# A change to a kernel

A Trainium2 kernel in raw Bass. Each change is traced through the code before it is run; then its result is given, and at the end why.

## The inputs

From the reference program:

~~~python
D_MODEL = 1024
BATCH = 1
SEQ = 256
DEPTH = 2
HEAD_DIM = 64
N_HEADS = D_MODEL // HEAD_DIM
N_HEADS_A = N_HEADS // 2
N_KV_A = N_HEADS_A // 4
N_HEADS_B = N_HEADS - N_HEADS_A
D_FF = 4 * D_MODEL
GRID_W = 64
AXIAL_THETA = 10000.0
ROPE_THETA = 500000.0
ROPE_DIM = HEAD_DIM // 4
BLOCK_Q = 128
DILATED_PATTERNS = ((128, 1), (512, 4), (2048, 16))
NORM_EPS = 1e-6
NEG_INF = -1e30
QA_W = N_HEADS_A * HEAD_DIM
KVA_W = N_KV_A * HEAD_DIM
QB_W = N_HEADS_B * HEAD_DIM
IN_W = QA_W + 2 * KVA_W + 3 * QB_W
MIX_W = QA_W + QB_W
D_MIX = D_MODEL
A_HEADS = (3 * D_MIX) // (8 * HEAD_DIM)
A_WIDTH = A_HEADS * HEAD_DIM
IDX_HEADS = 4
IDX_DIM = HEAD_DIM
DSA_TOPK_MAX = 256
B_HEADS = D_MIX // (4 * HEAD_DIM)
B_QK_DIM = HEAD_DIM // 2
B_WIDTH = B_HEADS * HEAD_DIM
SUBLN_EPS = 1e-5
C_HEADS = A_HEADS
C_WIDTH = C_HEADS * HEAD_DIM
MOBA_BLOCK = 256
MOBA_TOPK = 3
ROPE_FRACTION = 4
MAX_POS_OFFSET = 1024
Q_BLOCK = 128
MOBA_Q_BLOCK = 32
D_FF_2 = 2816
N_EXPERTS = 8
TOP_K_EXPERTS = 2
def setup_inputs(seed=0):
    out = dict(first_inputs(seed))
    for name, value in second_inputs(seed + 1).items():
        if name != "x":
            out[name + "_2"] = value
    return out
def setup_inputs(seed=0):
    import zlib
    import numpy as np
    out = dict(_drawn_inputs(seed))
    spreads = {}
    factors = {'q_norm': 4.516,
     'k_norm': 4.526,
     'out_norm_a': 2.868,
     'out_norm_b': 3.338,
     'diff_lambda_2': 8.0,
     'diff_subln_2': 8.0,
     'b_ada_2': 2.916,
     'g_attn_2': 8.0,
     'g_ffn_2': 7.713,
     'g_final_2': 5.496}
    for name, (base, spread) in spreads.items():
        noise = np.random.default_rng([zlib.crc32(name.encode()), seed]).standard_normal(out[name].shape)
        drawn = base * np.exp(spread * noise) if base else spread * noise
        out[name] = __import__('jax').numpy.asarray(drawn.astype(out[name].dtype))
    for name, factor in factors.items():
        out[name] = (out[name] * factor).astype(out[name].dtype)
    return out
~~~

## The kernel

This version passes the check below. Parts that the changes do not touch are left out, as marked.

~~~python
from contextlib import ExitStack
import itertools
import numpy as np
import concourse.bass as bass
from concourse import mybir
F32 = mybir.dt.float32
F32R = mybir.dt.float32r
I32 = mybir.dt.int32
ALU = mybir.AluOpType
ACT = mybir.ActivationFunctionType
AX = mybir.AxisListType
P = 128
# ... lines 13 to 59 left out
for _name, _w in (("ident", P), ("ones", P), ("before", P), ("iota", P), ("dilated", TT * SEQ), ("causal", TT * SEQ),
# ... lines 61 to 77 left out
def constants():
# ... lines 79 to 85 left out
    put("ident", np.eye(P))
# ... lines 87 to 155 left out
def build(nc, A, out):
    ctx = ExitStack()
    with ctx:
# ... lines 159 to 195 left out
        ident, ones, before, iota = k_("ident"), k_("ones"), k_("before"), k_("iota")
# ... lines 197 to 216 left out
        bank = [ctx.enter_context(nc.psum_tensor(f"bank{i}", [P, COL], F32)) for i in range(8)]
# ... lines 218 to 248 left out
        ada_used, ada_t, ada_e, gate_out = sem("ada_used"), sem("ada_t"), sem("ada_e"), sem("gate_out")
# ... lines 250 to 418 left out
        def _(sp):
# ... lines 420 to 436 left out
            def tile(parts):
                prev = ring.before_raw()
                t, s, _, _ = ring.next()
# ... lines 440 to 580 left out
        def _(pool):
# ... lines 582 to 677 left out
        def _(dve):
# ... lines 679 to 688 left out
            def lo(n=TILE):
                t, s, q, _ = ring.next()
                dve.wait_ge(hi_done, t + 1)
                dve.tensor_tensor(w_lo[:, q, 0:n], raw(s)[:, 0:n], w_hi[:, q, 0:n].bitcast(F32), ALU.subtract).then_inc(lo_dve, 1)
            def pool_tiles(n):
                for _ in range(n):
# ... lines 695 to 1280 left out
                    link(dve.tensor_tensor(cmp[:, 1], cmp[:, 1], k_("earlier", NE, NE), ALU.mult))
# ... lines 1282 to 1380 left out
        def _(act):
# ... lines 1382 to 1646 left out
                        square_halves()
                elif l < MOE:
                    def step(j, more):
                        up = 2 if isinstance(j, int) and j == 0 else 3 * j + 1
                        if more:
                            hi()
                        act.wait_ge(w_used, FREE_SPLIT + ring.start + up)
                        for t in range(TT):
                            act.activation(scr(X_ACT + t * F_GATED, F_GATED), bank[t][:, 0:F_GATED], ACT.Silu).then_inc(act_done, 1)
                        if more:
                            hi()
                        hi()
                        for t in range(TT):
                            hid_high_part(ub + j * TT, t, 2, bank[2 + t])
                    step(0, True)
                    with act.Fori(0, J - 2) as j:
                        ring.enter(j, 3)
                        step(j + 1, True)
                    ring.leave(J - 2)
                    step(J - 1, False)
                    ub += J * TT
                    first_tiles()
                else:
                    lg, nm, ex = rt[:, 0], rt[:, 2], rt[:, 3]
                    act.wait_ge(hr_t, 1)
                    for t in range(TT):
                        for c in range(2):
                            act.activation(h[:, t, c * COL:(c + 1) * COL], bank[2 * t + c][:, :], ACT.Copy).then_inc(hr_done, 1)
                    act.wait_ge(sel_done, 1)
                    for t in range(TT):
                        act.activation(ex[:, t, :], lg[:, t, :], ACT.Exp, bias=nm[:, t, 0:1]).then_inc(rex_done, 1)
                    def listed_rows(p, n):
                        act.wait_ge(gt_t, n + 1)
                        act.activation(listed_at[p], bank[6][:, 0:TT * P], ACT.Copy).then_inc(gt_e, 1)
                        for b in range(2):
                            act.activation(hT_hi[:, listed(p, b), :], by_two(bank[4 + b][:, :]), ACT.Copy).then_inc(gh_done, 1)
                    def output(n, used):
                        act.wait_ge(w_used, FREE_SPLIT + used)
                        if not (isinstance(n, int) and n == 0):
                            act.wait_ge(st_done, n)
                        for c in range(2):
                            act.activation(ye_hi[:, c * COL:(c + 1) * COL], bank[2 + c][:, :], ACT.Copy
                                           ).then_inc(ye_done, 1)
                    def experts(t0, loads0, n0):
                        def body(i, p, n, first, last):
                            expert_ring(ring, i, p, t0, loads0)
                            te = t0 + i * (2 * MT) + MT * p
                            def step(j, up, more=True):
                                if more:
                                    hi()
                                act.wait_ge(w_used, FREE_SPLIT + up)
                                act.activation(scr(X_MACT, F_GATED), bank[0][:, 0:F_GATED], ACT.Silu).then_inc(act_done, 1)
                                if more:
                                    hi()
                                hi()
                                hid_high_part(ub + n * MJ + j, 0, 2, bank[1])
                            step(0, te + (2 if first else 1))
                            if not first:
                                output(n - 1, te + 2)
                            step(1, te + 4)
                            if not last:
                                listed_rows((p + 1) % 2, n + 1)
                            expert_steps(act, ring, lambda j: step(j, te + 3 * j + 1, not (last and isinstance(j, int))))
                        listed_rows(0, n0)
                        each_expert(act, n0, body)
                        output(n0 + NE - 1, t0 + NE * MT)
                    experts(t0, loads0, 0)
                    act.wait_ge(flag_done, 1)
                    full = act.value_load(flag[0:1, 0:1], min_val=0, max_val=SEQ)
                    with act.If(full > P):
                        t1, loads1 = expert_after(t0, loads0)
                        ring.t, ring.i, ring.loads = t1, 0, list(loads1)
                        hi()
                        hi()
                        experts(t1, loads1, NE)
            squares()
        @block.tensor
        def _(pe):
            ring = Tiles(POOLED)
            def product(dst, a_hi, a_lo, b_hi, b_lo, start, stop_):
# ... lines 1727 to 1733 stand in the diff
                    for k in range(KC):
                        o = (k % 2) * SEQ + t * P
                        ins = pe.transpose(bank[banks[k // 2]][:, o:o + P], h[:, t, k * P:(k + 1) * P], ident)
                        if t == TT - 1:
                            ins.then_inc(tp_done, 1)
                turned[0] += 1
            xns, turned = [0], [0]
            def turn_half(c, banks):
                for t in range(TT):
                    if turned[0]:
                        pe.wait_ge(xu_done, PARTS * (turned[0] - 1) + TT * c + (TT if c and banks == PT else t + 1))
                    else:
                        pe.wait_ge(x_in, 16)
                    for k in range(KC // 2 * c, KC // 2 * (c + 1)):
                        ins = pe.transpose(turned_at(k, banks)[:, t * P:(t + 1) * P], x[:, t, k * P:(k + 1) * P], ident)
                        if t == TT - 1:
                            ins.then_inc(tp_done, 1)
                turned[0] += c
            def rows_split(k):
                if k % 2 == 0:
                    pe.wait_ge(hl_done, splits_before(turned[0] - 1) + k // 2 + 1)
            def lhs(k, t):
                s = slice(t * P, (t + 1) * P)
                return hT_hi[:, k, s], hT_lo[:, k, s]
            def lhs_mlp(k, t):
                return lhs(mlp_slot(k), t)
            def lhs_listed(k, t):
                s = slice((k % 2) * P, (k % 2 + 1) * P)
                return hT_hi[:, k // 2, s], hT_lo[:, k // 2, s]
            def next_low():
                t_, _, q, _ = ring.next()
                if ring.by_pool(t_):
                    pe.wait_ge(lo_pool, ring.ranked(t_) + 1)
                else:
                    pe.wait_ge(lo_dve, FREE_RAW + ring.ranked(t_) + 1)
                return q
            def rows_of(dst, left, n, k0, nk, first, last, ntt=TT, ready=None):
                q = next_low()
                for k in range(nk):
                    s = slice(k * n, (k + 1) * n)
                    if ready:
                        ready(k0 + k)
                    for t in range(ntt):
                        ins = product(dst[t][:, 0:n], *left(k0 + k, t), w_hi[:, q, s], w_lo[:, q, s],
                                      first and k == 0, last and k == nk - 1)
                ins.then_inc(w_used, 1)
            def up(dst, left, ntt, n, ready=None):
                for a in range(2):
                    rows_of(dst, left, n, 4 * a, 4, a == 0, a == 1, ntt, ready)
            def rows_one(k):
                pe.wait_ge(hl_done, splits_before(turned[0] - 1) + k + 1)
            def down(at, nd, ntt, dst, first, last):
                pe.wait_ge(hidl_done, at + ntt)
                for b in range(nd):
                    q = next_low()
                    for i in range(2):
                        f = 2 * b + i
                        for t in range(ntt):
                            o = slice(t * P, (t + 1) * P)
                            for c in range(2):
                                s = slice(i * D + c * COL, i * D + (c + 1) * COL)
                                ins = product(dst(t, c), hid_hi[:, f, o], hid_lo[:, f, o], w_hi[:, q, s], w_lo[:, q, s],
                                              first and f == 0, last and f == 2 * nd - 1)
                    ins.then_inc(w_used, 1)
            def down_last(at, nd, between):
                pe.wait_ge(hidl_done, at + TT)
                q = [next_low() for _ in range(nd)]
                for c in range(2):
                    for t in range(TT):
                        o = slice(t * P, (t + 1) * P)
                        for f in range(2 * nd):
                            s = slice(f % 2 * D + c * COL, f % 2 * D + (c + 1) * COL)
                            ins = product(bank[(FA, PT)[c][t]][:, :], hid_hi[:, f, o], hid_lo[:, f, o], w_hi[:, q[f // 2], s],
                                          w_lo[:, q[f // 2], s], False, f == 2 * nd - 1)
                        if c and t:
                            ins.then_inc(w_used, nd)
                        else:
                            ins.then_inc(part_done, 1)
                        if c and not t:
                            between()
            def turn_hidden(at, ntt, n, src, width_, dst):
                for t in range(ntt):
                    pe.wait_ge(sq_done, at + t + 1)
                    for f in range(n):
                        ins = pe.transpose(dst[t][:, f * P:(f + 1) * P],
                                           scr(src + t * width_ + f * P, P), ident)
                    ins.then_inc(ht_done, 1)
            pe.wait_ge(c_in, 16)
            def gate_row(l, i, b):
                if b == 0:
                    pe.wait_ge(ada_e, 5 * l + 1)
                o = (2 + 3 * (i // 2)) * D + (i % 2) * COL
                pe.matmul(bank[b][:, :], ones, big[:, o:o + COL], start=True, stop=True).then_inc(ada_t, 1)
            ub = 0
            for l in LAYERS:
                m = l % DEPTH
                U0, NU, T0, Q0 = UNIT0[l], UNITS[l], TILE0[l], TURN0[l]
                evacuated = PGE0[l]
                if l == 0:
                    turn_half(0, ATT_BANKS)
# ... lines 1834 to 1839 stand in the diff
                    for i, b in enumerate(GATE_BANKS):
                        gate_row(l - 1, i, b)
                else:
                    turn_rows(ATT2_BANKS)
                    if l == DEPTH:
                        gate_row(l - 1, 0, 1)
                        gate_row(l - 1, 1, 0)
                def banks_of(two):
                    return [bank[b] for b in two]
                def in_tile(i, to, waits_rows=False):
                    c, n, k0, nk = in_tiles(l)[i]
                    rows_of(banks_of(to), lhs, n, k0, nk, k0 == 0, k0 + nk == KC,
                            ready=(rows_split if l < DEPTH else rows_one) if waits_rows else None)
                def turn_heads(b):
                    to = (TURN_BANK1 if l < DEPTH else TURN_BANK2)[b]
                    for i, (where, c) in enumerate(turn_of(l, b)):
                        for t in range(TT):
                            src = prj[:, t, c:c + P] if where == "prj" else h[:, t, c:c + P]
                            o = i * SEQ + t * P
                            ins = pe.transpose(bank[to][:, o:o + P], src, ident)
                    ins.then_inc(qt_done, 1)
                def chunks_in(n):
                    pe.wait_ge(qte_done, Q0 + n)
                def scores(u):
                    if u:
                        pe.wait_ge(mx_done, 4 * (U0 + u - 1) + 2)
                    q, k = chunks(l, u)
                    for t in range(TT):
                        for s, (base, dims) in enumerate(bases(l, u)):
                            r = slice(base, base + dims)
                            ins = pe.matmul(bank[SC[(2 * u + s) % 3]][:, t * SEQ:(t + 1) * SEQ], qkT[r, q, t * P:(t + 1) * P],
                                            qkT[r, k, :], start=True, stop=True)
                            if t == TT - 1:
                                ins.then_inc(sc_done, 1)
                def turn_scores(u):
                    n0 = 4 * (U0 + u)
                    for s in range(1 if is_diff(l, u) else 2):
                        if s == 0:
                            pe.wait_ge(nrm_done, n0 + (4 if is_diff(l, u) else 2))
                            pe.wait_ge(pta_done, U0 + u)
                        else:
                            pe.wait_ge(nrm_done, n0 + 4)
                            pe.wait_ge(ptb_done, pairs_before(l, u))
                        for k in range(TT):
                            for t in range(TT):
                                o = k * SEQ + t * P
                                ins = pe.transpose(bank[PT[s]][:, o:o + P], sp_set(s, u)[:, t, k * P:(k + 1) * P], ident)
                        ins.then_inc(ptb_t if s else pta_t, 1)
                def values(u):
                    pe.wait_ge(pta_done, U0 + u + 1)
                    vc = v_columns(l, u)
                    if is_diff(l, u):
                        for t in range(TT):
                            for k in range(TT):
                                ins = pe.matmul(bank[OB][:, t * SEQ + HD * u:t * SEQ + HD * (u + 1)],
                                                pt_set(0)[:, k * SEQ + t * P:k * SEQ + (t + 1) * P], prj[:, k, vc[0]:vc[0] + HD],
                                                start=k == 0, stop=k == TT - 1)
                    else:
                        n = pairs_before(l, u)
                        pe.wait_ge(ptb_done, n + 1)
                        if n > PAIR0[l]:
                            pe.wait_ge(yl_done, n)
                        elif l >= DEPTH:
                            pe.wait_ge(yd_copied, m + 1)
                        for k in range(TT):
                            for s in range(2):
                                ins = pe.matmul(bank[OB][HD * s:HD * (s + 1), (u % 2) * SEQ:(u % 2 + 1) * SEQ],
                                                prj[:, k, vc[s]:vc[s] + HD], pt_set(s)[:, k * SEQ:(k + 1) * SEQ],
                                                start=k == 0, stop=k == TT - 1)
                    ins.then_inc(av_done, 1)
                def squares_sum(u0, to):
                    pe.wait_ge(ysq_done, PAIR0[l] + u0 + 4)
                    pe.wait_ge(masks_in, 16)
                    for t in range(TT):
                        for i in range(4):
                            ins = pe.matmul(bank[to][:, t:t + 1], y_square(u0 + i)[:, t * P:(t + 1) * P], ones[:, 0:1],
                                            start=i == 0, stop=i == 3)
                    ins.then_inc(ys_done, 1)
                def out_tile(i, to, first, last):
                    a = OUT_TILES[i][1]
# ... lines 1920 to 1994 left out
                else:
# ... lines 1996 to 2012 left out
                    for n in range(NU + 2):
# ... lines 2014 to 2032 left out
                            in_tile(8, FA)
                        if n == 2:
                            pe.wait_ge(pge_done, evacuated + 5 * TT)
                            in_tile(9, FA)
                            in_tile(10, FA)
                        if n == 3:
                            pe.wait_ge(rope_c_done, m + 1)
                            pe.wait_ge(pge_done, evacuated + 6 * TT)
                            turn_heads(4)
                            turn_heads(5)
                            chunks_in(5)
                            turn_heads(6)
                        if n == 4:
                            chunks_in(7)
                            in_tile(11, FA)
                        if n == 5:
                            in_tile(12, FA)
                        if n == 6:
                            pe.wait_ge(rope_a_done, m + 1)
                            turn_heads(7)
                            turn_heads(8)
                        if n == 7:
                            pe.wait_ge(yd_normed, TT * (m + 1))
                            for c in range(2):
                                for t in range(TT):
                                    o = c * SEQ + t * P
                                    ins = pe.transpose(bank[FA[0]][:, o:o + P], yd[:, t, c * P:(c + 1) * P], ident)
                            ins.then_inc(yd_t, 1)
                        if n == 9:
                            pe.wait_ge(ydl_done, m + 1)
                            pe.wait_ge(yl_done, PAIR0[l] + C2 // 2)
                            out_tile(0, FA, True, False)
                    pe.wait_ge(mx_done, 4 * (U0 + NU))
                    out_tile(1, PT, True, False)
                    pe.wait_ge(yl_done, PAIR0[l] + NU - ND)
                    out_tile(2, FA, False, True)
                    out_last(PT, lambda: None, False)
                if l >= DEPTH:
                    turn_rows(FF2_BANKS)
                    ring.stage(3 if l < MOE else MORE_RAW, 3, 1)
                ring.mark()
                J = steps(l)
                if l < MOE:
                    nd = 2 if l < DEPTH else 1
                    nf, wid = (4, F_UP) if l < DEPTH else (2, F_GATED)
                    a2 = X_ACT2
                    def mlp_rows(k):
                        if k == 0:
                            pe.wait_ge(hl_done, splits_before(turned[0]) + 1)
                        else:
                            if k == 2:
                                turn_half(1, MLP_BANKS)
                            rows_split(k)
                    def sums_at(t, c):
                        return bank[(FA, PT)[c][t]][:, :]
                    def step(j, first=False):
                        ready = None
                        if isinstance(j, int) and j == 0:
                            ready = mlp_rows if l < DEPTH else rows_one
                        up([bank[0], bank[1]], lhs_mlp if l < DEPTH else lhs, TT, COL, ready)
                        if not (isinstance(j, int) and j == 0):
                            down(ub + TT * (j - 1), nd, TT, sums_at, first, False)
                        turn_hidden(ub + TT * j, TT, nf, a2, wid, [bank[2], bank[3]])
                    step(0)
                    step(1, True)
                    with pe.Fori(0, J - 2) as j:
                        ring.enter(j, 2 + nd)
                        step(j + 2)
                    ring.leave(J - 2)
                    down_last(ub + TT * (J - 1), nd, lambda: turn_half(0, ATT_BANKS) if l < DEPTH - 1 else None)
                    ub += TT * J
                    if l < DEPTH:
                        pe.wait_ge(ada_used, NPIECE * 9 * (l + 1))
                        pe.wait_ge(act_done, ub)
                        for i, v in enumerate(COLUMN_VECTORS):
                            for k in range(KC):
                                o = v * D + k * P
                                ins = pe.matmul(bank[0][:, KC * i + k:KC * i + k + 1], big[:, o:o + P], ones[:, 0:1],
                                                start=True, stop=True)
                        ins.then_inc(ada_t, 1)
# ... lines 2113 to 2118 stand in the diff
                                  k == 0, k == KC - 1)
                ins.then_inc(lgt_done, 1)
                for t in range(TT):
                    for k in range(KC):
                        ins = pe.transpose(bank[2 * t + k // 4][:, (k % 4) * P:(k % 4 + 1) * P], htf[:, k, t * P:(t + 1) * P], ident)
                ins.then_inc(hr_t, 1)
                pe.wait_ge(lge_done, 1)
# ... lines 2126 to 2131 stand in the diff
                pe.matmul(bank[5][:, NE:2 * NE], ones, sel[:, 0, :], start=True, stop=False)
                pe.matmul(bank[5][:, NE:2 * NE], before, sel[:, 1, :], start=False, stop=True)
                pe.matmul(bank[5][:, 2 * NE:3 * NE], ones, sel[:, 0, :], start=True, stop=False)
                pe.matmul(bank[5][:, 2 * NE:3 * NE], ones, sel[:, 1, :], start=False, stop=True).then_inc(cnt_done, 1)
                def gather(n):
                    pe.wait_ge(g_done, TT * n + TT)
                    if isinstance(n, int) and n % NE == 0:
                        pe.wait_ge(ma_done, 4 * n + 1)
                    else:
                        pe.wait_ge(ma_done, 4 * n - 3)
                    if not (isinstance(n, int) and n == 0):
                        pe.wait_ge(gt_e, n)
                    for k in range(KC):
                        for t in range(TT):
                            ins = pe.matmul(bank[4 + k // 4][:, (k % 4) * P:(k % 4 + 1) * P], h[:, t, k * P:(k + 1) * P],
                                            scr(X_G + t * P, P), start=t == 0, stop=t == TT - 1)
                    ins.then_inc(ga_done, 1)
                    for t in range(TT):
                        ins = pe.transpose(bank[6][:, t * P:(t + 1) * P], scr(X_G + t * P, P), ident)
                    ins.then_inc(gt_t, 1)
                def scatter(p, n):
                    pe.wait_ge(yel_done, 2 * n + 2)
                    pe.wait_ge(gt_e, n + 1)
                    for t in range(TT):
                        for c in range(2):
                            dst, ones_at = bank[4 + 2 * t + c][:, :], listed_at[p][:, t * P:(t + 1) * P]
                            pe.matmul(dst, ones_at, ye_hi[:, c * COL:(c + 1) * COL], start=True, stop=False)
                            ins = pe.matmul(dst, ones_at, ye_lo[:, c * COL:(c + 1) * COL], start=False, stop=True)
                    ins.then_inc(st_done, 1)
                def sums(n, j, first, last):
                    down(ub + n * MJ + j, 1, 1, lambda t, c: bank[2 + c][:, :], first, last)
                def experts(t0, n0):
                    def body(i, p, n, first, last):
                        ring.t, ring.i, ring.split = t0 + i * (2 * MT) + MT * p - (not first), 0 if first else 2, 3
                        pe.wait_ge(gl_done, 2 * n + 2)
                        def rows_up(j):
                            up([bank[0]], lambda k, t: lhs_listed(k + KC * p, t), 1, COL)
                        def turn(j):
                            turn_hidden(ub + n * MJ + j, 1, 2, X_MACT2, F_GATED, [bank[1]])
                        rows_up(0)
                        if not first:
                            sums(n - 1, MJ - 1, False, True)
                        turn(0)
                        rows_up(1)
                        if not first:
                            scatter(1 - p, n - 1)
                        sums(n, 0, True, False)
                        turn(1)
                        if not last:
                            gather(n + 1)
                        with pe.Fori(0, MJ - 2) as j:
                            ring.enter(j, 3)
                            rows_up(j + 2)
                            sums(n, j + 1, False, False)
                            turn(j + 2)
                        ring.leave(MJ - 2)
                    if n0 == 0:
                        pe.wait_ge(hr_done, 2 * TT)
                    gather(n0)
                    each_expert(pe, n0, body)
                    sums(n0 + NE - 1, MJ - 1, False, True)
                    scatter(1, n0 + NE - 1)
                t0 = ring.t
                experts(t0, 0)
                pe.wait_ge(flag_done, 1)
                full = pe.value_load(flag[0:1, 0:1], min_val=0, max_val=SEQ)
                with pe.If(full > P):
                    experts(t0 + NE * MT, NE)
_INS = ["x", "norm1", "w_in", "q_norm", "k_norm", "out_norm_a", "out_norm_b", "w_out", "norm2", "w_mlp_in",
        "w_mlp_out", "final_norm", "c_2", "positions_2", "w_in_2", "w_out_2", "diff_lambda_2", "diff_subln_2",
        "w_ada_2", "b_ada_2", "g_attn_2", "g_ffn_2", "w_ff_gate_2", "w_ff_up_2", "w_ff_down_2", "w_router_2",
        "w_exp_gate_2", "w_exp_up_2", "w_exp_down_2", "g_final_2"]
def kernel(**inputs):
    import concourse.bacc as _bacc
    from concourse.bass_utils import run_bass_kernel_spmd as _run
    nc = _bacc.Bacc("TRN2", target_bir_lowering=False, num_devices=1)
    arrays = {f"in_{n}": np.ascontiguousarray(inputs[n]) for n in _INS}
    arrays["in_consts"] = constants()
    A = {n[3:]: nc.dram_tensor(n, a.shape, mybir.dt.from_np(a.dtype), kind="ExternalInput").ap()
         for n, a in arrays.items()}
# ... lines 2212 to 2215 left out
~~~

## The check

Each version is built for the chip and then run in the instruction-level simulator with its race detector on. The run must end, and the outputs must be finite and agree with the reference within bounds. A version can fail by a data race, a semaphore race, a deadlock, NaN or inf, wrong values, a read of memory that it has not written, or a refusal by the build. The simulator fills memory that was never written with NaN and refuses most reads of bytes that still belong to an earlier tile. The race detector takes semaphore waits and drains, with what follows from them, as order. Queue order serves between TensorE's matmuls and transposes, except in the row-tile case below; on another engine it does not order a compute instruction's write after an earlier compute instruction's read, whatever the distance. It also counts as data races, when nothing orders them, two engines on one PSUM bank and 32-partition quadrant, reads included; two matmuls from different row tiles of one tiling mode into one bank and quadrant; and two Pool instructions in which different Q7 cores both read or both write the same 16 partitions, the cores being counted from each operand's start partition. A wait on an engine's compute instruction covers its earlier compute instructions. Most reads of SBUF or PSUM bytes last written under another tensor's name are refused, padding included.

## Change 1, to the kernel above

~~~diff
--- before.py
+++ after.py
@@ -1727,7 +1727,11 @@
                 pe.matmul(dst, a_hi, b_hi, start=start, stop=False)
                 pe.matmul(dst, a_hi, b_lo, start=False, stop=False)
                 return pe.matmul(dst, a_lo, b_hi, start=False, stop=stop_)
+            def keep_busy(b, n):
+                for _ in range(n):
+                    pe.transpose(bank[b][:, 0:P], ident, ident)
             def turn_rows(banks):
+                keep_busy(0, 30)
                 for t in range(TT):
                     xns[0] += 1
                     pe.wait_ge(xn_done, xns[0])
@@ -1834,6 +1838,7 @@
                     turn_half(1, ATT_BANKS)
                     pe.wait_ge(r_in, 16 * R_LOADS)
                     pe.transpose(bank[1][:, 0:NG], slab[0:NG, S_RAW:S_RAW + P], ident[0:NG, 0:NG]).then_inc(gc_t, 1)
+                    keep_busy(0, 17)
                 elif l < DEPTH:
                     turn_half(1, ATT_BANKS)
                     pe.wait_ge(hl_done, splits_before(turned[0] - 1) + 2)
@@ -2113,6 +2118,7 @@
                     if l == DEPTH:
                         ring.stage()
                     continue
+                keep_busy(7, 36)
                 pe.wait_ge(hl_done, splits_before(turned[0]))
                 for k in range(KC):
                     ins = product(bank[6][0:NE, 0:SEQ], wr_hi[:, k, :], wr_lo[:, k, :], hT_hi[:, k, :], hT_lo[:, k, :],
@@ -2126,6 +2132,7 @@
                 for t in range(TT):
                     ins = pe.transpose(bank[4][:, t * NE:(t + 1) * NE], lgT[:, t * P:(t + 1) * P], ident[0:NE, 0:NE])
                 ins.then_inc(lg_done, 1)
+                keep_busy(7, 12)
                 pe.wait_ge(sel_done, 2)
                 sel = rt[:, 5]
                 pe.matmul(bank[5][:, 0:NE], before, sel[:, 0, :], start=True, stop=True)
~~~

### Trace

1. The hunks, in diff order.
   - Hunk 1 defines `keep_busy(b, n)`: n transposes of `ident` by `ident` into `bank[b][:, 0:P]`, with no wait and no increment. It also puts `keep_busy(0, 30)` at the head of `turn_rows`, before the `xn_done` wait.
   - Hunk 2 adds `keep_busy(0, 17)` for l == 0, after the transpose into `bank[1]` that increments `gc_t`.
   - Hunk 3 adds `keep_busy(7, 36)` before the `hl_done` wait that precedes the router products.
   - Hunk 4 adds `keep_busy(7, 12)` after the `lg_done` increment and before the wait on `sel_done`.
   - No semaphore, pool tag or shape of an older instruction changes.

2. Legality of the new operands. `ident` is [128, 128] in SBUF, and the destination is 128 fp32 columns, 512 bytes, inside one 2 KiB bank. `pe.transpose(bank[...][:, o:o + P], h[...], ident)` already uses the same form. `ident` is loaded before use: `pe.wait_ge(c_in, 16)` stands ahead of the layer loop. The operand is legal and written, so the only matter left is who else holds banks 0 and 7.

3. The callers of `turn_rows`. The printed ones are `turn_rows(ATT2_BANKS)` in the last branch (l >= DEPTH) and `turn_rows(FF2_BANKS)` under `if l >= DEPTH`. With DEPTH = 2 the first call is at l = 2, directly after the body of l = 1.

4. What PE last put in bank 0 at the end of l = 1. After `down_last`, the block `if l < DEPTH:` waits `ada_used >= NPIECE * 9 * 2` and `act_done >= ub`, then writes `bank[0][:, KC * i + k:KC * i + k + 1]` for each column vector. With KC = D_MODEL/128 = 8, those are columns 0 to 8·len(COLUMN_VECTORS) − 1. The last matmul increments `ada_t`. These sums have to be taken out of PSUM by VectorE or ScalarE, since the Trainium skill's PSUM page allows no other engine to read PSUM.

5. Question: does PE wait for that evacuation before the new transposes? The line that guards it is in `gate_row`: `if b == 0: pe.wait_ge(ada_e, 5 * l + 1)`. At l = 2 it is reached by `gate_row(l - 1, 1, 0)`, hence `ada_e >= 6`. The count reads as five evacuations per layer: one for the columns, then four gate rows. So 6 is exactly the evacuation of the column sums of layer 1. The code therefore states that bank 0 is busy until then.

6. The order on PE at l = 2 after the change: column matmuls into bank 0 with `ada_t`; at most a ring bookkeeping step; `turn_rows(ATT2_BANKS)`, whose first act is now 30 transposes into `bank[0][:, 0:128]`; then `xn_done` waits; then `gate_row(1, 0, 1)` into bank 1; and only then `gate_row(1, 1, 0)` with the `ada_e` wait. Before the change nothing of `turn_rows` was named for bank 0 ahead of its own wait. Now the first of the 30 follows the last column matmul with no wait between.

7. Could an earlier wait cover it? `ada_used` and `act_done` are met before the column matmuls, and the evacuation needs the `ada_t` increment of the last of those matmuls. Nothing waited on earlier can follow from it. The `xn_done` wait comes after the transposes. The reader and the transposes are unordered, in the same bank and in all four quadrants. Bytes overlap too: column 0 onward receives identity values, so the ada columns may also come out wrong.

8. The same call at l = 3 follows `down_last` of l = 2. There the column block is skipped, and bank 0's `Silu` reads lie behind the `hidl_done` wait through the hidden rows. No comparable pending read shows there.

9. The `FF2_BANKS` call comes after attention. `mx_done >= 4 * (U0 + NU)` is waited on, which covers score reads of bank 0 if it is an SC bank; the bank lists are in left-out lines, so this stays open.

10. Hunk 2: bank 0 is written at l = 0 after `turn_half(1, ATT_BANKS)`. Whether `ATT_BANKS` holds bank 0 is not printed. The `gc_t` reader uses bank 1, which is not touched.

11. Hunks 3 and 4: the transposes into bank 7 stand before the `hl_done` wait, so they would matter if `FF2_BANKS` held 7, which is not printed. For hunk 4 the router reads shown are in banks 0 to 6, and `scatter` writes bank 7 later on the same engine.

12. Weighing: the bank 0 overwrite at l = 2 exists on every schedule, because PE has no wait between the column sums and the filler, while the evacuation can begin only after those sums finish. A race detector that counts semaphore order would report it, ahead of any comparison of values. Wrong values are the second possibility. The forecast is a data race in bank 0 at the start of layer 2.

Verdict before the run: it fails with a data race (chance of passing: 5 in 100).

### Result

The version failed with a data race.

~~~text
PsumBankConflict: PSUM bank conflict (core 0): Activation READ(bank0) and the earlier PE WRITE(bank0) both use PSUM bank 0, partitions 0-31, and nothing orders them: the earlier instruction is PE instruction #2848 and engine Activation is only synchronized with PE instructions through #2830.
Prior Instruction I-10073 :  PE Matmult out=[dt.float32@bank0_set:[[512, 128], [1, 128]]] in=[dt.float32@const_set:[[1932, 128], [1, 128]], dt.float32@const_set:[[1932, 128], [1, 128]]] start_tensor_calc=True stop_tensor_calc=True is_transpose=True tile_size=(128, 128) tile_position=(0, 0) 
Current Instruction I-5854 : ACT Activation wait:S[ada_t]>=6 out=[dt.float32@modcol_set+32:[[64, 128], [1, 32]]] in=[dt.float32@bank0_set:[[512, 128], [1, 32]], 0, 1, 0] func=ActivationFunctionType.Copy  update:S[ada_e]++1
~~~

## Trying a fix

Steps 5 to 7 found this fault. The message's Activation read is the 32-column Copy that waits for `ada_t` >= 6 and increments `ada_e`; it is ordered only after PE through #2830, while filler #2848 from `keep_busy(0, 30)` writes bank 0. The fillers need `ada_e` >= 6 first.

~~~diff
--- before.py
+++ after.py
@@ -1846,4 +1846,6 @@
                         gate_row(l - 1, i, b)
                 else:
+                    if l == DEPTH:
+                        pe.wait_ge(ada_e, 5 * (l - 1) + 1)
                     turn_rows(ATT2_BANKS)
                     if l == DEPTH:
~~~

The wait puts the 30 fillers after the Copy. It should not deadlock: the message shows that Copy synchronized with PE only through #2830, so it needs nothing from `turn_rows`. The count 6 matches `gate_row`. Still open are bank 0 at the `FF2_BANKS` call, where the printed score wait likely suffices, and bank 7 before the router's `hl_done` wait, where a pending read would make a second race. Chance of passing: 77 in 100.

The patched version passed the check.

The run confirms that `ada_e` >= 6 before the fillers of layer 2 closes the race without deadlock, though the patched version was not run on a chip. The ScalarE lines that raise `ada_e` are left out, so that the sixth increment belongs to this Copy is inferred from the message and from `gate_row`, and the pass agrees with it. It cures the fault and keeps every filler. The run also reports no conflict at the bank 0 and bank 7 places left open. The later `ada_e` wait in `gate_row(l - 1, 1, 0)` is now redundant, and no other printed place needs mending.

## Why change 1 failed

The rule comes from the check: two engines on one PSUM bank and quadrant need an order, reads included. Before the change, the `ada_e` wait in `gate_row(l - 1, 1, 0)` supplied it, because `turn_rows(ATT2_BANKS)` put nothing into bank 0 with that read pending.

A chip could be harmed, though it was not run: the Trainium skill's PSUM page says such an overlap raises `PSUM_COLLISION` with mostly wrong reads, and a late read would find identity values.

The trace in hindsight. Step 6 decided it: the filler follows the last column matmul and precedes the `ada_e` wait. Step 5's five evacuations per layer hold. Step 4's reader is ScalarE over 32 columns, so `COLUMN_VECTORS` has four entries.

One detail of step 11 is false and changes nothing: only hunk 3's filler stands before the `hl_done` wait, while hunk 4's comes after it, behind the `lg_done` increment, as step 1 says. Steps 3 and 7 hold.

Steps 9, 10 and 11 left `ATT_BANKS`, `FF2_BANKS` and the score banks open because those lists are left out. The patched version keeps all four hunks, with bank 0 still used at the `FF2_BANKS` call, so the check finds no fault in any of these places. The trace named no separate second fault, only wrong values from the same overwrite.

To carry over. When filler matmuls or transposes are put at the head of a shared helper, check at each call whether another engine still has a read or a write pending in the filler's PSUM bank and quadrants, and whether that access is ordered before the filler, by a wait ahead of it or by what follows from an earlier wait, or only before what comes after the helper.
